# A change to a kernel

A Trainium2 kernel in raw Bass. Each change is traced through the code before it is run; then its result is given, and at the end why.

## The inputs

From the reference program:

~~~python
D_MODEL = 1024
BATCH = 1
SEQ = 512
DEPTH = 1
PLE_DIM = 256
M_HEADS = 4
M_HEAD_DIM = 128
M_WIDTH = M_HEADS * M_HEAD_DIM
M_CONV = 4
M_CHUNK = 64
DA_HEADS = 4
DA_HEAD_DIM = 64
DA_V_DIM = 2 * DA_HEAD_DIM
DA_QK_WIDTH = DA_HEADS * 2 * DA_HEAD_DIM
DA_WIDTH = DA_HEADS * DA_V_DIM
Q_BLOCK = 128
REL_BUCKETS = 32
REL_MAX_DIST = 128
D_FF = 2816
FFN_CONV = 3
N_BRANCHES = 2
EPS = 1e-6
NEG_BIG = -1e30
SPLITS = (M_WIDTH, M_WIDTH, M_WIDTH, M_WIDTH, M_HEADS, M_HEADS,
          DA_QK_WIDTH, DA_QK_WIDTH, DA_WIDTH, N_BRANCHES * D_MODEL)
IN_COLS = sum(SPLITS)
_first_inputs = first_inputs
DEPTH_2 = 2
N_MIXERS = 3
BLOCK = 128
NORM_EPS = 1e-6
SB_HEADS = 16
SB_HEAD_DIM = 64
SB_WIDTH = SB_HEADS * SB_HEAD_DIM
MLA_HEADS = 8
MLA_NOPE_DIM = 128
MLA_ROPE_DIM = 64
MLA_QK_DIM = MLA_NOPE_DIM + MLA_ROPE_DIM
MLA_V_DIM = 128
MLA_Q_RANK = 256
MLA_KV_RANK = 128
MLA_WIDTH = MLA_HEADS * MLA_V_DIM
ROPE_THETA = 10000.0
SWA_HEADS = 16
SWA_KV_HEADS = 4
SWA_HEAD_DIM = 64
H_A = 8
def setup_inputs(seed=0):
    out = dict(first_inputs(seed))
    for name, value in second_inputs(seed + 1).items():
        if name != "x":
            out[name + "_2"] = value
    for name, value in third_inputs(seed + 2).items():
        if name != "x":
            out[name + "_3"] = value
    return out
def setup_inputs(seed=0):
    import zlib
    import numpy as np
    out = dict(_drawn_inputs(seed))
    spreads = {}
    factors = {'m_conv_b': 7.518,
     'norm_ple_g': 8.0,
     'l0_norm_2': 8.0,
     'l1_norm_2': 8.0,
     'l1_q_a_norm_2': 8.0,
     'l1_kv_a_norm_2': 8.0,
     'l1_q_head_norm_2': 8.0,
     'l1_k_head_norm_2': 8.0,
     'norm_post_g_3': 23.424,
     'b_ada_3': 8.0,
     'norm_pre_g_3': 8.0,
     'sgu_ln_g_3': 6.527,
     'sgu_ln_b_3': 6.444,
     'sgu_b_3': 6.519,
     'fox_b_f_3': 3.939,
     'gnorm_a_g_3': 5.737,
     'gnorm_b_g_3': 5.94}
    for name, (base, spread) in spreads.items():
        noise = np.random.default_rng([zlib.crc32(name.encode()), seed]).standard_normal(out[name].shape)
        drawn = base * np.exp(spread * noise) if base else spread * noise
        out[name] = __import__('jax').numpy.asarray(drawn.astype(out[name].dtype))
    for name, factor in factors.items():
        out[name] = (out[name] * factor).astype(out[name].dtype)
    return out
~~~

## The kernel

This version passes the check below. Parts that the changes do not touch are left out, as marked.

~~~python
from contextlib import ExitStack
import numpy as np
import concourse.bass as bass
from concourse import mybir
F32 = mybir.dt.float32
F32R = mybir.dt.float32r
ALU = mybir.AluOpType
ACT = mybir.ActivationFunctionType
AX = mybir.AxisListType
P = 128
S = 512
D = 1024
# ... lines 13 to 82 left out
def build(nc, x_in, p_in, par_in, con_in, hot_in, rows_in, sguw_in, w_in, ada_in, rel_tmp, out, stage):
    with ExitStack() as ctx:
# ... lines 85 to 87 left out
        def sem(name):
            if name not in sems:
                sems[name] = ctx.enter_context(nc.semaphore(name))
            return sems[name]
        X = sb("X", [P, DT, S])
# ... lines 93 to 117 left out
        def mlh(h):
            return G_MLH + h + (h > 0)
        LAT = 5
        LATE_EARLY = slice(ZOFF[3], STRIPS), slice(0, ZOFF[3])
        def pick(h, k):
            return CON[0:k, COFF["ident"] + h:COFF["ident"] + h + 1].to_broadcast([k, P])
        class Carve:
            def __init__(self, at=0):
                self.at = at
            def __call__(self, n):
                piece = ARENA[:, self.at:self.at + n]
                self.at += n
                assert self.at <= ARENA_N, self.at
                return piece
            def tiles(self, k, n=S):
                return self(k * n).rearrange("p (k n) -> p k n", k=k)
        a = Carve(ARENA_N - 10 * S)
        ACC2, FIRST, SQ, ACC1, NT, NRS = a(S), a(S), a.tiles(3), a(S), a.tiles(3), a(S)
        SQ2 = ARENA[:, 10240:10240 + 2 * S].rearrange("p (k n) -> p k n", k=2)
        SQP = ARENA[:, 8704:8704 + 8 * S].rearrange("p (k n) -> p k n", k=8)
        a = Carve()
        VM = a(NQ * M_HEADS * M_V).rearrange("p (e h n) -> p e h n", e=NQ, h=M_HEADS)
        OG, QB, KB = a.tiles(4), a.tiles(2), a.tiles(2)
        AMB, ARG, CQ = a(STRIPS), [a(STRIPS) for _ in range(2)], a.tiles(2)
        NUM = a(M_HEADS * NQ * M_V).rearrange("p (h t n) -> p h t n", h=M_HEADS, t=NQ)
        lrow_at = a.at
        LROW = [a(S) for _ in range(5)] + [ARG[0][:, 0:S]]
        SQJ = LROW[4]
        MCOL = ARENA[:, ARENA_N - 64:ARENA_N].rearrange("p (c n) -> p c n", c=4)
        a = Carve()
        AJ, AT = a.tiles(2), a.tiles(2)
        a = Carve(NQ * M_HEADS * M_V + 4 * S)
        BT, QB_, KB_, SS = a.tiles(4), a.tiles(2), a.tiles(2), a.tiles(4)
        SQB_ = a(S)
        a = Carve(lrow_at)
        VD, RSB_ = a.tiles(NQ, DA_W), a(S)
        a = Carve(ARENA_N - 1600)
        HB_, TB_ = a.tiles(2), a(S)
        HOT = ARENA[:, ARENA_N - 1600:ARENA_N - 1600 + 2 * NREL]
        a = Carve()
        GS, MIX, MT = a.tiles(4), a.tiles(8), a.tiles(2)
        a = Carve()
        CV, GE, GT = a.tiles(4), a.tiles(2), a.tiles(2)
        ada_at = a.at
        a = Carve(ada_at + 3 * 2048)
        PIN = a.tiles(2)
        CV0 = ARENA[:, ada_at:ada_at + 4 * S].rearrange("p (k n) -> p k n", k=4)
        a = Carve(14 * S)
        ADA = [a(2048) for _ in range(3)]
        CROW = a(D)
        CROWP = PSF[:, 4 * S:4 * S + D]
        ACC = ARENA[:, ada_at:ada_at + DT * S].rearrange("p (k n) -> p k n", k=DT)
        a = Carve()
        PPR, PSG = a.tiles(8), a.tiles(2)
        a = Carve()
        SV, SG, SQ_, SK_ = a.tiles(NQ, D), a.tiles(8), a.tiles(2), a.tiles(2)
        AZ, LB, ST = [a(STRIPS) for _ in range(2)], [a(STRIPS) for _ in range(2)], a(S)
        a = Carve()
        LV, LG, SQR = a.tiles(NQ, D), a.tiles(8), a.tiles(4)
        RAW = QKT0 = a.tiles(4)
        QKT = [QKT0, a.tiles(4)]
        RK, KBASE = a(S), a(S)
        PB, PT = a.tiles(2), a.tiles(2)
        RQ = PB[:, 0, :]
        GATE_T = SQR[:, 1, :]
        a = Carve()
        GSQ = ARENA[:, 0:8 * S].rearrange("p (k n) -> p k n", k=8)
        UG, VGT, FV = a.tiles(4), a.tiles(NQ, 512), a.tiles(NQ, 512)
        LNB, SGW, SGB = a.tiles(2), a(1024).rearrange("p (h i) -> p h i", h=8), a(512).rearrange("p (q i) -> p q i", q=4)
        YA, YB = a.tiles(4), a.tiles(4)
        FQ, FK = a.tiles(2), a.tiles(2)
        PB_, PT_ = a.tiles(2), a.tiles(2)
        NCUM = YB[:, 2, :]
        STAT = a(64)
        n_panels = NPANEL
        block = ctx.enter_context(nc.Block())
        def psb(b, rows=slice(0, P)):
            return PS[rows, b, :]
        @block.sync
        def _(sp):
# ... lines 198 to 205 stand in the diff
            def panel(g, s):
                sp.wait_ge(sem("w_lo"), g - 1)
                sp.dma_start(WT[s][:, :], w_in[bass.ds(g, 1)].rearrange("a p n -> (a p) n")).then_inc(sem(f"w_dma{s}"), 16)
            def stream(g0, g1):
                if g0 >= g1:
                    return
                if g0 % 2:
                    panel(g0, 1)
                    g0 += 1
                n = (g1 - g0) // 2
                if n > 0:
                    with sp.Fori(0, n) as i:
                        panel(g0 + 2 * i, 0)
                        panel(g0 + 2 * i + 1, 1)
                if (g1 - g0) % 2:
                    panel(g1 - 1, (g1 - 1) % 2)
            def store():
                for k in range(DT):
                    if k < LAST:
                        sp.wait_ge(sem("x_added"), k + 1)
                    else:
                        sp.wait_ge(sem("x_final"), k - LAST + 1)
                    sp.dma_start(out[:, k, :], X[:, k, :]).then_inc(sem("out_dma"), 16)
                sp.wait_ge(sem("out_dma"), 16 * DT)
            stream(2, G_MERGE + 3)
            sp.wait_ge(sem("da_done"), 1)
            sp.dma_start(CROW, rows_in[:, 1536:1536 + D]).then_inc(sem("c_dma"), 16)
            for k in range(3):
                sp.dma_start(ADA[k], ada_in[k]).then_inc(sem(f"ada_dma{k}"), 16)
            stream(G_MERGE + 3, G_FFN1 + 2)
            sp.wait_ge(sem("ada_used"), NADA)
            sp.dma_start(PIN, p_in).then_inc(sem("p_dma"), 16)
            stream(G_FFN1 + 2, n_panels)
            store()
        @block.gpsimd
        def _(pool):
            def low(g, s, width=PANEL):
                pool.wait_ge(sem("w_hi"), g + 1)
                for c in range(0, width, PANEL // 4):
                    e = slice(c, c + PANEL // 4)
                    i = nc.gpsimd.tensor_tensor(WL[s][:, e], WT[s][:, e], WH[s][:, e].bitcast(F32), ALU.subtract)
                    i.then_inc(sem("w_lo" if c + PANEL // 4 == width else "w_piece"), 1)
            low(0, 0, PANEL // 2)
            with pool.Fori(0, (n_panels - 1) // 2) as i:
                low(2 * i + 1, 1)
                low(2 * i + 2, 0)
            if n_panels % 2 == 0:
                low(n_panels - 1, 1)
        @block.tensor
        def _(pe):
            n = dict(sq=0, acc=0, h=0, pending=False)
            tiles = [0]
            opened = dict(g=-1, piece=4)
            def open_panel(g):
                pe.wait_ge(sem("w_lo"), g + 1)
                return g
            def open_pieces(g):
                pe.wait_ge(sem("w_hi"), g + 1)
                opened.update(g=g, piece=0)
                return g
            def piece(g, end):
                if opened["g"] == g and end > PANEL // 4 * opened["piece"]:
                    q = (end - 1) // (PANEL // 4)
                    opened["piece"] = q + 1
                    if q == 3:
                        pe.wait_ge(sem("w_lo"), g + 1)
                    else:
                        pe.wait_ge(sem("w_piece"), 1 + 3 * (g - 1) + q + 1)
            def take():
                t = tiles[0]
                tiles[0] += 1
                b = t % 2
                if t >= 2:
                    pe.wait_ge(sem(f"a_free{b}"), t // 2)
                return b
            def exact3(o, w, r, first, last, part=None):
                i0 = nc.tensor.matmul(o, w[0], r[0], start=first, stop=False, skip_group_check=True)
                if part and part[2]:
                    piece(part[0], part[1])
                nc.tensor.matmul(o, w[0], r[1], start=False, stop=False, skip_group_check=True)
# ... lines 286 to 1037 left out
                for k in ks:
                    pe.wait_ge(sem("gsq_ready"), 4 * q + k + 1)
                    m = nc.tensor.matmul(psb(b), ONES, GSQ[:, 4 * q + k, :], start=k == 0, stop=k == 3)
                return m
            n["att"] = NQ * MLA_HEADS
            fox_panel(-1)
            pe.wait_ge(sem("ncum_ready"), 1)
            fox_score(0)
            for v in range(FOX_TILES):
                j = v % NQ
                if v + 1 < FOX_TILES:
                    fox_score(v + 1)
                fox_panel(v)
                if v == 6:
                    gate_sums(0, range(4), take()).then_inc(sem("a_done"), 1)
                if v >= FOX_TILES - 8:
                    e, k = divmod(v - FOX_TILES + 8, 4)
                    if k == 0:
                        if e == 0:
                            open_panel(G_OUT4)
                        ob[e] = take()
                    out_step(G_OUT4, (YH, YL), "gy_ready", P * e, ob[e], k)
                pe.wait_ge(sem("pn_ready"), n["att"] + v + 1)
                pe.wait_ge(sem("pt_ready"), n["att"] + v - 1)
                for kb in range(j + 1):
                    m = nc.tensor.transpose(PS[:, 4 + v % 2, P * kb:P * (kb + 1)], PB_[:, v % 2, P * kb:P * (kb + 1)], IDENT)
                m.then_inc(sem("ptr_ready"), 1)
                if v:
                    fox_values(v - 1)
            pe.wait_ge(sem("fo_read"), 3)
            gate_sums(1, range(3), 6)
            fox_values(FOX_TILES - 1)
            gate_sums(1, (3,), 6).then_inc(sem("gsum_ready"), 1)
            open_pieces(G_OUT4 + 1)
            for e in range(2):
                ahead_steps(G_OUT4 + 1, P * e, 2 + e, 0, 4)
            for e in range(2):
                for k in range(4, DT):
                    out_step(G_OUT4, (YH, YL), "gy_ready", P * e, ob[e], k)
            for e in range(2):
                ahead_steps(G_OUT4 + 1, P * e, 2 + e, 4, DT, frees=e == 0)
            for g in range(G_OUT4 + 2, G_OUT4 + 4):
                open_pieces(g)
                feature_tiles(g, g % 2, 8, 256, y_hi, y_lo, (0, P))
            post_sum(2, behind=lambda: shift_ahead(G_FFN3, 2))
            ffn(G_FFN3, sums="tiles", shift=2)
            def last_add(k, src):
                m = nc.tensor.matmul(psb(LAST_BANKS[k]), IDENT, src[:, k, :], start=src is X, stop=src is not X, skip_group_check=True)
                if src is not X:
                    m.then_inc(sem("last_added"), 1)
            post_sum(0, lambda: (last_add(0, X), last_add(1, X)))
            for k in range(LAST):
                if k + 2 < LAST:
                    last_add(k + 2, X)
                pe.wait_ge(sem("last_norm"), k + 1)
                last_add(k, ACC)
        @block.scalar
        def _(act):
            n = dict(nt=0, ms=0, acc=0, ru=0, rr=0, att=0, x=0)
            tiles = [0]
            def f(o, i, fn, **kw):
                return nc.scalar.activation(o, i, fn, **kw)
            def high(g, s, width=PANEL):
                act.wait_ge(sem(f"w_dma{s}"), 16 * (g // 2 + 1))
                if g >= 2:
                    act.wait_ge(sem("w_used"), g - 1)
                nc.scalar.copy(WH[s][:, 0:width], WT[s][:, 0:width]).then_inc(sem("w_hi"), 1)
            def next_panel(g):
                if g + 1 < n_panels:
                    high(g + 1, (g + 1) % 2)
            def take():
                t = tiles[0]
                tiles[0] += 1
                act.wait_ge(sem("a_done"), t + 1)
                return t % 2
            def skip(k):
                tiles[0] += k
            def free(i, b):
                i.then_inc(sem(f"a_free{b}"), 1)
            def fresh(k):
# ... lines 1118 to 1124 stand in the diff
                f(SQ[:, (k - 1) % 3, :] if k else ACC1, src[:, k, :], ACT.Square).then_inc(sem("sq_ready"), 1)
            def settle(acc=DT - 1):
                n["ms"] += 1
                n["acc"] += acc
                if n["ms"] > 1:
                    n["x"] += DT
            def squares(src, k0=0, k1=DT):
                for k in range(k0, k1):
                    fresh(k)
                    square(src, k)
            def raw(gain, k0=0, k1=DT, dst=HH):
                for k in range(k0, k1):
                    fresh(k)
                    f(dst[:, k, :], X[:, k, :], ACT.Copy, scale=gain(k)).then_inc(sem("hh_ready"), 1)
                    square(X, k)
            def post_root(bank):
                act.wait_ge(sem("ms_ready"), n["ms"])
                f(COLS[:, 40:44], PS[:, bank:bank + NQ, 0], ACT.Sqrt, scale=1.0 / D, bias=par("eps")).then_inc(sem("root_ready"), 1)
            def raw_after_post(gain, dst=HH):
                for k in range(DT):
                    fresh(k)
                    f(dst[:, k, :], X[:, k, :], ACT.Copy, scale=gain(k)).then_inc(sem("hh_ready"), 1)
                    f(SQP[:, k, :], X[:, k, :], ACT.Square).then_inc(sem("sq_ready"), 1)
                settle(acc=0)
            def sqrt_ahead():
                f(COLS[:, 31:32], par("eps"), ACT.Sqrt)
            def root():
                act.wait_ge(sem("ms_ready"), n["ms"])
                f(NRS, psb(3), ACT.Sqrt, scale=1.0 / D, bias=par("eps")).then_inc(sem("root_ready"), 1)
            def take_raw():
                n["rr"] += 1
                tiles[0] += 1
                act.wait_ge(sem("raw_ready"), n["rr"])
                return (tiles[0] - 1) % 2
            def normalise(shift=None, last=None, meanwhile=None, early=None):
                for k in range(DT):
                    if k == 3 and early:
                        early()
                    act.wait_ge(sem("nt_ready"), n["nt"] + k + 1)
                    if last is not None:
                        if k < DT - 1:
                            act.wait_ge(sem("raw_used"), n["ru"] + k + 1)
                        else:
                            act.wait_ge(sem("a_done"), last + 1)
                    if shift is None:
                        i = nc.scalar.copy(HH[:, k, :], NT[:, k % 3, :])
                    else:
                        i = f(HH[:, k, :], NT[:, k % 3, :], ACT.Identity, bias=shift(k))
                    i.then_inc(sem("hh_ready"), 1)
                    if k == 5 and meanwhile:
                        meanwhile()
                n["nt"] += DT
                if last is not None:
                    n["ru"] += DT - 1
            def out_gemm(g0, gain, ahead=False):
                for q in range(4):
                    if not (ahead and q == 0):
                        next_panel(g0 + q)
                    if not (ahead and q == 1):
                        skip(2)
                    if q:
                        raw(gain, 2 * q - 2, 2 * q)
                sqrt_ahead()
                raw(gain, 6)
                settle()
            def v_panel(g, dst, c0):
                next_panel(g)
                for q in range(2):
                    b = take()
                    free(nc.scalar.copy(dst[:, 2 * q:2 * q + 2, c0:c0 + 256], PS[:, b, :].rearrange("p (t n) -> p t n", t=2)), b)
            def gate_panel(g, dst, fn):
                next_panel(g)
# ... lines 1197 to 1203 stand in the diff
                if k == 6:
                    next_panel(G_IF)
                fresh(k)
                f(HH[:, k, :], X[:, k, :], ACT.Copy, scale=par("norm_mix", k)).then_inc(sem("hh_ready"), 1)
                f(SQP[:, k, :], X[:, k, :], ACT.Square).then_inc(sem("sq_ready"), 1)
            settle(acc=0)
            root()
            skip(1)
            next_panel(G_OG)
            b = take_raw()
            free(f(OG[:, 0, :], psb(b), ACT.Sigmoid), b)
            def og_last():
                b = take_raw()
                free(f(OG[:, 1, :], psb(b), ACT.Sigmoid), b)
                next_panel(G_OG + 1)
            normalise(last=2, meanwhile=og_last)
            for q in range(2):
                b = take()
                free(f(OG[:, 2 + q, :], psb(OG_BANKS[q]), ACT.Sigmoid), b)
            nc.scalar.preload_act_table_set("natural_log_exp_and_others")
            act.wait_ge(sem("az_ready"), 1)
            act.dma_start(HOT[0:33, 0:NREL], hot_in).then_inc(sem("hot_dma"), 16)
            f(LROW[4][0:4, :], LROW[4][0:4, :], ACT.Exp, scale=-1.0)
            act.drain()
            f(LROW[4][0:4, :], LROW[4][0:4, :], ACT.Ln, bias=1.0).then_inc(sem("lf_ready"), 1)
            for q in range(2):
                next_panel(G_VM + q)
                for e in range(2):
                    b = take()
                    free(nc.scalar.copy(VM[:, 2 * e:2 * e + 2, 2 * q:2 * q + 2, 0:P], PS[:, b, :].rearrange("p (t h n) -> p t h n", t=2, h=2)), b)
            act.wait_ge(sem("relrow_ready"), 1)
            act.dma_start(rel_tmp, HOT[0:4, NREL:2 * NREL]).then_inc(sem("rel_out"), 16)
            act.wait_ge(sem("ucol_mm"), 1)
            nc.scalar.copy(COLS[:, 32:48], PS[:, 7, 0:16])
            f(MCOL[:, 0, :].rearrange("p (h t) -> p t h", t=NQ), PS[:, 7, 16:32].rearrange("p (t h) -> p t h", t=NQ), ACT.Exp)
            act.drain().then_inc(sem("ucol_ready"), 1)
            skip(2 * M_HEADS)
            def m_silu(h, q):
                act.wait_ge(sem("mcv_ready"), 2 * h + q + 1)
                f((QB, KB)[q][:, h % 2, :], CQ[:, q, :], ACT.Silu).then_inc(sem("mqk_ready"), 1)
            def m_exp(h):
                for i in range(NQ):
                    e = ARG[h % 2][:, OFF[i]:OFF[i] + BLK[i]]
                    act.wait_ge(sem("arg_ready"), NQ * h + i + 1)
                    f(e, e, ACT.Exp).then_inc(sem("dm_ready"), 1)
            def m_num(h):
                act.wait_ge(sem("nd_ready"), h + 1)
                nc.scalar.copy(NUM[:, h, :, :].rearrange("p (c t) n -> p c (t n)", c=2), PS[:, 5:7, 0:2 * M_V]).then_inc(sem("num_ready"), 1)
                act.drain()
                for t in range(NQ):
                    f(SQJ[:, P * t:P * (t + 1)], NUM[:, h, t, 0:P], ACT.Square, accum_out=MCOL[:, 1, NQ * h + t:NQ * h + t + 1])
            def vd_copy(q, half):
                b = take()
                free(nc.scalar.copy(VD[:, 2 * half:2 * half + 2, 256 * q:256 * q + 256], PS[:, b, :].rearrange("p (t n) -> p t n", t=2)), b)
            next_panel(G_MQK)
            m_silu(0, 0)
            m_silu(0, 1)
            m_exp(0)
            next_panel(G_MQK + 1)
            m_silu(1, 0)
            for h in range(M_HEADS):
                if h + 1 < M_HEADS:
                    m_exp(h + 1)
                    m_silu(h + 1, 1)
                else:
                    vd_copy(0, 1)
                if h + 2 < M_HEADS:
                    next_panel(G_MQK + h + 2)
                elif h + 2 == M_HEADS:
                    next_panel(G_VD)
                    vd_copy(0, 0)
                m_num(h)
                if h + 2 < M_HEADS:
                    m_silu(h + 2, 0)
            act.wait_ge(sem("rel_out"), 16)
            act.dma_start(BT, bass.AP(rel_tmp.tensor, 1, [[1, P], [NREL, DA_HEADS], [1, S]])).then_inc(sem("bt_dma"), 16)
            act.drain().then_inc(sem("msq_ready"), 1)
            sqrt_ahead()
            act.wait_ge(sem("mden_ready"), 1)
            f(MCOL[:, 3, :], MCOL[:, 3, :], ACT.Sqrt, scale=1.0 / P).then_inc(sem("mrs_ready"), 1)
# ... lines 1284 to 1467 left out
            def raw_final(k):
                fresh(k)
                f(YH[:, k, :], X[:, k, :], ACT.Copy, scale=COLS[:, 32 + k:33 + k]).then_inc(sem("hh_ready"), 1)
                square(X, k)
                if k >= 3:
                    act.wait_ge(sem("sq_acc2"), k - 2)
                f(SQ2[:, (k - 1) % 2, :] if k else ACC2, X[:, k, :], ACT.Square, scale=par("norm_final", k)).then_inc(sem("sq_ready2"), 1)
# ... lines 1475 to 1735 left out
            for k in range(LAST):
                act.wait_ge(sem("last_added"), k + 1)
                nc.scalar.copy(X[:, k, :], psb(LAST_BANKS[k])).then_inc(sem("x_added"), 1)
        @block.vector
        def _(dve):
# ... lines 1741 to 1763 left out
            def raw_lo(k, gain, dst=(HH, HL)):
                dve.wait_ge(sem("hh_ready"), n["hh"] + k + 1)
                stt(out=dst[1][:, k, :], in0=X[:, k, :], scalar=gain(k), in1=dst[0][:, k, :].bitcast(F32),
# ... lines 1767 to 1771 left out
            def normalise(gain, shift=None, meanwhile=None):
                for k in range(DT + 2):
                    if k < DT:
                        if k >= 3:
                            dve.drain()
                        stt(out=NT[:, k % 3, :], in0=X[:, k, :], scalar=gain(k), in1=NRS, op0=ALU.mult, op1=ALU.mult)\
# ... lines 1778 to 1807 left out
            def add_out(gain, dst=(HH, HL), meanwhile=None, ahead=None):
                for k in range(DT):
                    if ahead and k in (2, 3):
                        dve.wait_ge(sem("ahead_done"), k - 1)
                        tt(X[:, k, :], psb(ahead[k - 2]), X[:, k, :], ALU.add)
                    else:
                        b = take()
                        free(tt(X[:, k, :], psb(b), X[:, k, :], ALU.add), b)
# ... lines 1816 to 1945 left out
            for q in range(2):
                nc.vector.tensor_reduce(COLS[:, 25 + q:26 + q], TB_[:, 64 * q:64 * q + 64], AX.X, ALU.add)
# ... lines 1948 to 1974 left out
            def da_softmax(v):
# ... lines 1976 to 1978 left out
                nc.vector.tensor_reduce(COLS[:, 20 + p:22 + p], PS[:, 2 + p:4 + p, 0:w], AX.X, ALU.max)
# ... lines 1980 to 2075 left out
            def ffn(gain, shift, conv_on, dst, m=0):
# ... lines 2077 to 2081 left out
                def shift_col(q):
                    o, at = FIRST_SHIFTS[q] if m == 2 else (SHIFT_BANKS[m][q], 0)
                    nc.vector.tensor_reduce(COLS[:, 28 + q:29 + q], PS[:, o, at:at + 2], AX.X, ALU.add)
                def first_up():
                    dve.wait_ge(sem("a_done"), t0 + 4)
                    for q in range(2):
                        o, at = FIRST_SHIFTS[2 + q]
                        nc.vector.tensor_reduce(COLS[:, 24 + q:25 + q], PS[:, o, at:at + 2], AX.X, ALU.add)
# ... lines 2090 to 2204 left out
            ffn(lambda k: par("norm_ffn", k), None, True, X)
# ... lines 2206 to 2218 left out
            for k in range(8):
# ... lines 2220 to 2223 left out
                tt(X[:, k, :], X[:, k, :], PSG[:, k % 2, :], ALU.add).then_inc(sem("pg_used"), 1)
# ... lines 2225 to 2248 left out
            for k in range(DT):
                stt(out=X[:, k, :], in0=X[:, k, :], scalar=par("norm_final", k), in1=FIRST, op0=ALU.mult, op1=ALU.mult)
# ... lines 2251 to 2356 left out
            def mla_softmax(v):
# ... lines 2358 to 2360 left out
                nc.vector.tensor_reduce(COLS[:, 20 + j:21 + j], PS[:, 2 + v % 2, 0:P * (j + 1)], AX.X, ALU.max)
# ... lines 2362 to 2432 left out
            def post(s, gain, dst=(HH, HL)):
                post_factor()
                for k in range(DT + 2):
# ... lines 2436 to 2439 left out
                    if k < DT:
                        dve.drain()
                        tt(X[:, k, :], X[:, k, :], NT[:, k % 3, :], ALU.add)
# ... lines 2443 to 2445 left out
            def last_post(s):
                post_factor()
                for k in range(DT):
# ... lines 2449 to 2451 left out
                    else:
                        dve.drain()
                        tt(X[:, k, :], X[:, k, :], ACC[:, k, :], ALU.add).then_inc(sem("x_final"), 1)
# ... lines 2455 to 2458 left out
            nc.vector.tensor_reduce(COLS[:, 30:31], PS[:, SHIFT_BANKS[1][0], 0:2], AX.X, ALU.add)
# ... lines 2460 to 2462 left out
            def raw_u(q, b, done="raw_ready"):
                o, at = U_SHIFTS[q]
                nc.vector.tensor_reduce(COLS[:, 24 + q:25 + q], PS[:, o, at:at + 2], AX.X, ALU.add)
# ... lines 2466 to 2525 left out
            def fox_softmax(v):
                j = v % NQ
                dve.wait_ge(sem("s_ready"), n["att"] + v + 1)
                nc.vector.tensor_reduce(COLS[:, 20 + j:21 + j], PS[:, 2 + v % 2, 0:P * (j + 1)], AX.X, ALU.max)
# ... lines 2530 to 2736 left out
~~~

## The check

Each version is built for the chip and then run in the instruction-level simulator with its race detector on. The run must end, and the outputs must be finite and agree with the reference within bounds. A version can fail by a data race, a semaphore race, a deadlock, NaN or inf, wrong values, a read of memory that it has not written, or a refusal by the build. The simulator fills memory that was never written with NaN and refuses most reads of bytes that still belong to an earlier tile.

## Change 1, to the kernel above

~~~diff
--- before.py
+++ after.py
@@ -198,8 +198,9 @@
             sp.dma_start(PAR[:, :], par_in).then_inc(sem("par_dma"), 16)
             sp.dma_start(WT[0][:, 0:PANEL // 2], w_in[0][:, 0:PANEL // 2]).then_inc(sem("w_dma0"), 16)
             for q in range(4):
-                sp.dma_start(X[:, 2 * q:2 * q + 2, :], x_in[:, 2 * q:2 * q + 2, :]).then_inc(sem(f"x_dma{q}"), 16)
-                if q == 0:
+                if q:
+                    sp.dma_start(X[:, 2 * q:2 * q + 2, :], x_in[:, 2 * q:2 * q + 2, :]).then_inc(sem(f"x_dma{q}"), 16)
+                else:
                     sp.dma_start(CON[:, 0:P], con_in[:, 0:P]).then_inc(sem("ones_dma"), 16)
             sp.dma_start(WT[1][:, :], w_in[1]).then_inc(sem("w_dma1"), 16)
             sp.dma_start(CON[:, P:], con_in[:, P:]).then_inc(sem("con_dma"), 16)
@@ -1118,7 +1119,7 @@
                 if n["ms"]:
                     act.wait_ge(sem("x_new"), n["x"] + k + 1)
                 else:
-                    act.wait_ge(sem(f"x_dma{k // 2}"), 16)
+                    act.wait_ge(sem(f"x_dma{k // 2}"), 32 if k == 1 else 16)
             def square(src, k):
                 if k >= 4:
                     act.wait_ge(sem("sq_acc"), n["acc"] + k - 3)
@@ -1197,7 +1198,9 @@
                 for q in range(2):
                     b = take()
                     free(f(dst[q], psb(b), fn), b)
+            act.dma_start(X[:, 0:1, :], x_in[:, 0:1, :]).then_inc(sem("x_dma0"), 16)
             act.wait_ge(sem("par_dma"), 16)
+            act.dma_start(X[:, 1:2, :], x_in[:, 1:2, :]).then_inc(sem("x_dma0"), 16)
             sqrt_ahead()
             high(0, 0, PANEL // 2)
             for k in range(DT):
~~~

### Trace

1. Hunks in order.
   - Sync block: the load of `X[:, 0:2, :]` (q = 0) leaves the SP queue. The loads for q = 1, 2, 3 stay with `x_dma1..3`, and `ones_dma` is still issued at q = 0.
   - `fresh(k)`: the wait on `x_dma0` is 16 for k = 0 and 32 for k = 1. For k = 2..7 it stays 16 on `x_dma1..3`.
   - Scalar block start: two ACT-queue DMAs, `X[:, 0:1, :]` before `act.wait_ge(sem("par_dma"), 16)` and `X[:, 1:2, :]` after it. Each does `.then_inc(sem("x_dma0"), 16)`.

2. Coverage of X. SP writes slices 2:4, 4:6 and 6:8. ACT writes slices 0 and 1. All eight feature slices are written once, and no two loads overlap. Source and destination are both `[128, 1, 512]` fp32, so no cast is asked of the ACT queue. A plain copy from ACT is legal HWDGE work, and dimension 0 remains the partition axis. Nothing is left unwritten.

3. Could the ACT queue hang? Its first DMA needs nothing. The next instruction waits for `par_dma`, which SP issues without waiting on X in the printed lines. The second DMA follows, then `sqrt_ahead()`, and `high(0, 0, PANEL // 2)`, which waits `w_dma0` ≥ 16 from an SP load also issued up front. `x_dma0` ends at 16 + 16 = 32, so the k = 1 wait can be met. There is no cycle here.

4. `fresh` by hand, with n["ms"] = 0 through the first loop and `settle(acc=0)` after it.
   - k = 0: `x_dma0` ≥ 16, reads `X[:, 0, :]`.
   - k = 1: `x_dma0` ≥ 32, reads `X[:, 1, :]`.
   - k = 4: `x_dma2` ≥ 16, reads `X[:, 4, :]`.
   - k = 7: `x_dma3` ≥ 16, reads `X[:, 7, :]`.

   For k = 1 the full 32 requires both DMAs complete, so that read is sound. For k = 4 and 7 each semaphore has a single DMA behind it.

5. Is the k = 0 wait tied to the first DMA? At that point both increments on `x_dma0` may be in flight, because the second DMA is issued before the k = 0 `fresh`. Between the two issues ACT waits only on `par_dma`, which reports SP's load of `PAR` and says nothing about `X[:, 0:1, :]`. `sqrt_ahead()` and `high` wait on no X load either. No instruction waits `x_dma0` ≥ 16 before the second DMA is issued.

6. Does the shared ACT queue order the completions? The Trainium skill's page "DMA: Bandwidth & Descriptors" states that completion is not FIFO per issuing engine, and that two DMAs in flight sharing one semaphore can satisfy a threshold through the later one's early engine completions. With 128 partitions as the slowest dimension, each DMA uses k = 16 engines. For example, 15 engines may have posted for slice 0 and one may have posted for slice 1 as well, which already gives 16. The wait passes while the remaining engine's share of slice 0 has not landed. Issue order on the queue does not close this.

7. Consequence: the k = 0 activation `f(HH[:, k, :], X[:, k, :], ACT.Copy, ...)` and the `SQP` square may read `X[:, 0, :]` before it is written. The same fault seen at the semaphore is that the value 16 can be reached by either DMA's increments. The data hazard follows from that ambiguous wait.

8. Other shared semaphores, as a comparison.
   - `w_dma{s}` takes many increments, but `panel` waits `w_lo` ≥ g - 1 first. For g = 2 that is `w_lo` ≥ 1, which follows `w_hi` ≥ 1, which follows ACT's wait `w_dma0` ≥ 16. Each load is therefore consumed before the next is issued.
   - `out_dma` is waited only at the total 16 * DT.

   Neither has an intermediate wait with two increments in flight; `x_dma0` now does.

9. Other readers of slice 0. DVE's `raw_lo` waits `hh_ready`, which follows ACT's wait, so it inherits that guarantee and no more. Other first reads of X on DVE lie in lines left out and cannot be judged.

10. Weighing. Shapes, coverage and progress close. The open item is the wait `x_dma0` ≥ 16 at k = 0, with two unordered DMAs incrementing the same semaphore. It is present on every schedule as a matter of ordering, even if the values in one run come out right. The forecast is that the race detector reports the semaphore first, with the possible early read of `X[:, 0, :]` as its data side. The residual chance of passing is that the detector treats DMAs on one queue as ordered.

Verdict before the run: it fails with a semaphore race (chance of passing: 13 in 100).

### Result

The version failed with a semaphore race.

~~~text
SemaphoreRace: Activation (I-9471) waits for semaphore $202 x_dma0 >= 16, which can be met by Activation (I-9464) (incremented it to 16) and also by Activation (I-9466) (incremented it to 32): on hardware the wait may pass after either.
~~~

## Trying a fix

Steps 5 and 6 found it: I-9471 is the k = 0 wait for 16 on `x_dma0` ($202), I-9464 the load of slice 0, I-9466 that of slice 1. A repair must order I-9466 behind completion of I-9464; a wait before its issue needs no new semaphore.

~~~diff
--- before.py
+++ after.py
@@ -1201,4 +1201,5 @@
             act.dma_start(X[:, 0:1, :], x_in[:, 0:1, :]).then_inc(sem("x_dma0"), 16)
             act.wait_ge(sem("par_dma"), 16)
+            act.wait_ge(sem("x_dma0"), 16)
             act.dma_start(X[:, 1:2, :], x_in[:, 1:2, :]).then_inc(sem("x_dma0"), 16)
             sqrt_ahead()
~~~

The new wait can count only slice 0's increments, and slice 1's follow it. The later k = 0 wait is then safe too; k = 1 still needs all 32. Slice 0's load precedes the wait and depends on nothing, so no cycle arises, and no space or semaphore is added. ACT now holds `high` until slice 0 lands. The remaining risk is a left-out reader of `x_dma0` or a second fault hidden by the first. Chance of passing: 93 in 100.

The patched version passed the check.

The run confirms that the added wait removes the race; the patched version was not run on a chip. It cures the fault with more order than needed, giving up the overlap of the two slice loads. "A repair must order I-9466 behind completion of I-9464" is too strong: in `fresh`, waiting for 32 at k = 0 too would also do as far as the printed waits show, though the read of slice 0 would then wait for slice 1; that variant was not run.

## Why change 1 failed

On a semaphore that only DMAs increment, a wait below the final total is sound only if the increments it does not count are ordered after it, or after those it counts. The Trainium skill's page "DMA: Bandwidth & Descriptors" supports this; by that page a chip could be harmed too: ACT could read part of slice 0 before it lands (not run). Before the change, one DMA incremented `x_dma0` once, so 16 had a single source. In change 1 slice 1's increments are ordered neither after the k = 0 wait nor after slice 0's increments.

The trace in hindsight. The forecast was right. Steps 5 and 6 decided it, and both hold. The early read of slice 0 in step 7 is the data side of the same fault, and the patched version does not have it. Step 9 left other DVE readers open because their lines are left out; the result names none of them. Step 10 doubted whether the detector would take two DMAs on one queue as ordered, and the message settles that it does not here.

To carry over. When one load is split into several DMAs, check every wait below the semaphore's final total: if an increment that the wait does not count is ordered neither after the wait nor after the increments that it counts, the wait does not show which DMA landed, even when one engine issued them all.
